# A change to a kernel

A Trainium2 kernel in raw Bass. Each change is traced through the code before it is run; then its result is given, and at the end why.

## The inputs

From the reference program:

~~~python
D_MODEL = 1024
BATCH = 1
SEQ = 128
DEPTH = 1
DEC_BATCH = 1
DEC_SEQ = 2048
PAST_LEN = 128
GRID_W = 64
D_MIX = D_MODEL
D_ATT = D_MIX // 2
D_CONV = D_MIX - D_ATT
HEAD_DIM = 64
V_DIM = 2 * HEAD_DIM
N_ATT_HEADS = D_ATT // V_DIM
CONV_W = 3
ROPE_FREQS = HEAD_DIM // 4
ROPE_BASE = 10000.0
Q_BLOCK = 128
EPS = 1e-6
SPLITS = (D_ATT, D_ATT, D_ATT, D_ATT, D_CONV, D_CONV, D_CONV, D_CONV)
D_IN = sum(SPLITS)
kernel_name = "hymba_diffattn_shortconv_dit_step"
_drawn_inputs = setup_inputs
def setup_inputs(seed: int = 0) -> dict:
    key = jax.random.key(seed)
    ks = jax.random.split(key, 20)
    f = jnp.float32
    nrm = lambda k, s, sc: jax.random.normal(k, s, f) * sc
    return {
        "x_prompt": nrm(ks[0], (BATCH, SEQ, D_MODEL), 1.0),
        "x_sample": nrm(ks[1], (DEC_BATCH, DEC_SEQ, D_MODEL), 1.0),
        "cache_k": nrm(ks[2], (DEC_BATCH, DEPTH, PAST_LEN, N_ATT_HEADS, 2, HEAD_DIM), 1.0),
        "cache_v": nrm(ks[3], (DEC_BATCH, DEPTH, PAST_LEN, N_ATT_HEADS, V_DIM), 1.0),
        "c": nrm(ks[4], (DEC_BATCH, D_MODEL), 1.0),
        "c_ctx": nrm(ks[5], (D_MODEL,), 1.0),
        "norm_w": 1.0 + nrm(ks[6], (DEPTH, D_MODEL), 0.02),
        "w_ada": nrm(ks[7], (DEPTH, D_MODEL, 3 * D_MODEL), 0.5 * D_MODEL ** -0.5),
        "b_ada": nrm(ks[8], (DEPTH, 3 * D_MODEL), 0.02),
        "w_in": nrm(ks[9], (DEPTH, D_MODEL, D_IN), D_MODEL ** -0.5),
        "q_norm_w": 1.0 + nrm(ks[10], (DEPTH, HEAD_DIM), 0.02),
        "k_norm_w": 1.0 + nrm(ks[11], (DEPTH, HEAD_DIM), 0.02),
        "lambda_q1": nrm(ks[12], (DEPTH, HEAD_DIM), 0.1),
        "lambda_k1": nrm(ks[13], (DEPTH, HEAD_DIM), 0.1),
        "lambda_q2": nrm(ks[14], (DEPTH, HEAD_DIM), 0.1),
        "lambda_k2": nrm(ks[15], (DEPTH, HEAD_DIM), 0.1),
        "subln_w": 1.0 + nrm(ks[16], (DEPTH, V_DIM), 0.02),
        "conv_w": nrm(ks[17], (DEPTH, CONV_W, D_CONV), CONV_W ** -0.5),
        "conv_b": nrm(ks[18], (DEPTH, D_CONV), 0.02),
        "w_out": nrm(ks[19], (DEPTH, D_MIX, D_MODEL), D_MIX ** -0.5),
    }
def setup_inputs(seed=0):
    import zlib
    import numpy as np
    out = dict(_drawn_inputs(seed))
    spreads = {}
    factors = {'cache_k': 8.0,
     'cache_v': 8.0,
     'norm_w': 2.843,
     'q_norm_w': 8.0,
     'k_norm_w': 2.739,
     'lambda_q1': 8.0,
     'lambda_k1': 4.597,
     'lambda_q2': 64.0,
     'lambda_k2': 8.0,
     'subln_w': 64.0,
     'conv_b': 26.682}
    for name, (base, spread) in spreads.items():
        noise = np.random.default_rng([zlib.crc32(name.encode()), seed]).standard_normal(out[name].shape)
        drawn = base * np.exp(spread * noise) if base else spread * noise
        out[name] = __import__('jax').numpy.asarray(drawn.astype(out[name].dtype))
    for name, factor in factors.items():
        out[name] = (out[name] * factor).astype(out[name].dtype)
    return out
~~~

## The kernel

This version passes the check below. Parts that the changes do not touch are left out, as marked.

~~~python
import math
from contextlib import ExitStack
import numpy as np
import concourse.bass as bass
from concourse import mybir
F32 = mybir.dt.float32
F32R = mybir.dt.float32r
ALU = mybir.AluOpType
ACT = mybir.ActivationFunctionType
AX = mybir.AxisListType
P = 128
D = 1024
DJ = D // P
SAMPLE, PROMPT, CACHE = 2048, 128, 128
T = SAMPLE + PROMPT
KEYS = SAMPLE + CACHE
KCOLS = KEYS + PROMPT
H = 4
HD = 64
N = 512
TG = T // N
GROUPS = [(g * N, N) for g in range(TG)] + [(SAMPLE, PROMPT)]
NG = len(GROUPS)
XG = 256
XGROUPS = [(g * XG, XG) for g in range(SAMPLE // XG)] + [(SAMPLE, PROMPT)]
KT = KEYS // P
TILES = T // P
EPS = 1e-6
LAM_INIT = 0.8 - 0.6 * math.exp(-0.3 * 0)
BANKS = 5
QK_UNITS = 2 * NG
CV = 5
CV_UNITS = CV * NG
QT = SAMPLE // P
ITS = H * QT // 4
TGROUPS = [(0, 4), (4, 4), (8, 4), (12, 4), (16, 1)]
PIECES = [(0, 1024), (1024, SAMPLE), (SAMPLE, KEYS)]
S_COMB, S_TR, S_PV, S_OUT = 2, 3, 5, 7
NT = H * QT
def wait(eng, sem, value):
    if isinstance(value, int) and value <= 0:
        return
    eng.wait_ge(sem, value)
def hymba_layer(nc, a):
    spill = {}
    for name, shape in (("k", [H, 2, P, KCOLS]), ("q", [H, 2, P, T]), ("v", [H, P, KT + 1, 2, P]),
                        ("ga", [H, P, T]), ("cv", [H, 2, P, T]), ("att", [H, P, T])):
        spill[name] = nc.dram_tensor(f"spill_{name}", shape, F32, kind="Internal").ap()
    ctx = ExitStack()
    with ctx:
        def sb(name, shape, dt=F32, c=ctx):
            return c.enter_context(nc.sbuf_tensor(name, shape, dt))
        def sem(name):
            return ctx.enter_context(nc.semaphore(name))
        ps = ctx.enter_context(nc.psum_tensor("ps", [P, 8, N], F32))
# ... lines 56 to 62 left out
        sc = sb("sc", [P, DJ, 2])
# ... lines 64 to 84 left out
            e0 = sb("e0", [P, 4, KEYS], F32, bctx)
            e1 = sb("e1", [P, 2, KEYS], F32, bctx)
            at = sb("at", [P, 2, 2, KT, 2 * P], F32R, bctx)
            atto = sb("atto", [P, 2, 2 * P], F32, bctx)
            stt = sb("stt", [P, 2, 8, 6], F32, bctx)
# ... lines 90 to 118 left out
        def useq(tg):
            c0, n = GROUPS[tg]
            return (up, 0, n) if tg == TG else (ub, c0, n)
# ... lines 122 to 164 left out
        s_ctx = sem("s_ctx")
        mx_done = sem("mx_done")
        mxc_done = sem("mxc_done")
        gm_done = sem("gm_done")
        exp_done = sem("exp_done")
        expc_done = sem("expc_done")
        d_done = sem("d_done")
        f_done = sem("f_done")
        fz_done = sem("fz_done")
        den_done = sem("den_done")
        rden_done = sem("rden_done")
        rl_done = sem("rl_done")
        coef_done = sem("coef_done")
        e1_done = sem("e1_done")
        a_ready = sem("a_ready")
        t_mm = sem("t_mm")
        t_hi = sem("t_hi")
        t_lo = sem("t_lo")
        pv_mm = sem("pv_mm")
        att_evac = sem("att_evac")
        att_stored = [sem(f"att_stored{i}") for i in range(2)]
        c_raw = [sem(f"c_raw{i}") for i in range(2)]
        c_whi = sem("c_whi")
        c_wlo = sem("c_wlo")
        c_at = sem("c_at")
# ... lines 190 to 203 left out
        V_UNITS = TILES
        QK0 = V_UNITS
        CV0 = V_UNITS + H * QK_UNITS
        ALL = CV0 + H * CV_UNITS
        XN = len(XGROUPS)
        CHUNKS = 32
        QKC, CVC = 4, 12
        CV_SLOT = [4, 1, 2, 3, 0]
        CV_RAW = [0, 1, 0, 1, 0]
        def f32(ap):
            return ap.bitcast(F32)
        def r32(ap):
            return ap.bitcast(F32R)
        def trbank(g):
            cnt = TGROUPS[g][1]
            return ps[:, 5 + g % 2, 0:cnt * P] if g < 4 else ps[:, 4, 2 * P:(2 + cnt) * P]
        @block.sync
        def _(sp):
            def load_w(c, buf):
                sp.dma_start(raw[:, buf], a["w_in"][c]).then_inc(s_raw[buf], 16)
# ... lines 224 to 232 left out
            for hf in range(6):
                wait(sp, mod_mm, hf - 1)
                sp.dma_start(wad[:, hf % 2], a["w_ada"][4 * hf:4 * hf + 4].rearrange("n p j c -> p n j c"))\
                    .then_inc(s_wada[hf % 2], 16)
# ... lines 237 to 317 left out
            def load_q(t, head, col):
                for ver in range(2):
                    for hl in range(2):
                        half = HD * (hl ^ ver)
                        sp.dma_start(f32(qb[half:half + HD, t, ver]),
                                     spill["q"][head, hl, :, col:col + P].rearrange("(m d) t -> d m t", m=2))\
                            .then_inc(s_q[t], 16)
            def load_k(head):
                for hl in range(2):
                    sp.dma_start(f32(kb[HD * hl:HD * hl + HD, head % 2]),
                                 spill["k"][head, hl, :, 0:KEYS].rearrange("(m d) t -> d m t", m=2)).then_inc(s_k, 16)
            def load_v(head, part):
                j0, j1 = (0, 9) if part == 0 else (9, KT)
                sp.dma_start(f32(vb[:, j0:j1]), spill["v"][head, :, j0:j1]).then_inc(s_v[part], 16)
# ... lines 332 to 345 left out
            for it in range(ITS):
                head = it // 4
                for t in range(4):
# ... lines 349 to 357 left out
                    if it + 1 < ITS:
                        load_q(t, (it + 1) // 4, ((it + 1) % 4) * 4 * P + t * P)
            sp.wait_ge(pv_mm, NT)
            sp.wait_ge(att_evac, NT // 2)
            for i in range(2):
                sp.wait_ge(att_stored[i], 16 * ITS)
            sp.wait_ge(pr_a, 3)
            sp.wait_ge(aux_stored, 16 * (1 + H + H * NG + 1))
            def loads(tg):
                c0, n = GROUPS[tg]
                par = tg % 2
                wait(sp, c_lo, 4 * tg)
                sp.dma_start(atr[:, :, 0:n], spill["att"][:, :, c0:c0 + n].rearrange("h p t -> p h t")).then_inc(c_at, 16)
                sp.dma_start(gar[:, :, 0:n], spill["ga"][:, :, c0:c0 + n].rearrange("h p t -> p h t")).then_inc(c_at, 16)
                wait(sp, o_mm, DJ * (tg - 1))
                for hl in range(2):
                    sp.dma_start(f32(mix[:, par, hl, H:DJ, 0:n]),
                                 spill["cv"][:, hl, :, c0:c0 + n].rearrange("f p t -> p f t")).then_inc(c_mix[par], 16)
                wait(sp, o_used, DJ * (tg - 1))
                sp.dma_start(xr[:, par, :, 0:n], a["xT"][:, :, c0:c0 + n]).then_inc(c_x[par], 16)
            def load_wo(n):
                wait(sp, c_wlo, n - 1)
                sp.dma_start(worw[:, n % 2], a["w_out"][n]).then_inc(c_raw[n % 2], 16)
            load_wo(0)
# ... lines 382 to 395 left out
        def _(pool):
            pool.memset(eps[:], EPS).then_inc(zr_ready, 1)
            pool.memset(lamc[:, 0:1], 1.0).then_inc(p_t1, 1)
            pool.wait_ge(s_rope, 16)
            with pool.Fori(0, H) as h:
                for u in range(QK_UNITS):
                    c0, n = GROUPS[u % NG]
                    k = QK_UNITS * h + u
                    if u == NG:
                        pool.wait_ge(aux_stored, 16 * (h + 2))
                    pool.wait_ge(z_used, QK0 + k + 1)
                    pool.wait_ge(lo_ready, 2 + k)
                    pool.tensor_tensor(qt1[:, 0:n], qzn[:, 0:n], cosT[:, c0:c0 + n], ALU.mult).then_inc(p_t1, 1)
                    pool.wait_ge(sh_ready, k + 1)
                    pool.tensor_tensor(qt2[:, 0:n], qt2[:, 0:n], sinT[:, c0:c0 + n], ALU.mult).then_inc(p_t2, 1)
                    pool.wait_ge(p_t1, 1 + k + 1)
                    pool.wait_ge(p_t2, k + 1)
                    pool.tensor_tensor(qt1[:, 0:n], qt1[:, 0:n], qt2[:, 0:n], ALU.add).then_inc(zr_ready, 1)
            def bc(x):
                return x.rearrange("p (m o) -> p m o", o=1).to_broadcast([P, 2, 3])
            def three(x):
                return x.rearrange("p (m c) -> p m c", m=2)
            def factors(n, b):
                pool.wait_ge(f_done, n + 1)
                pool.tensor_tensor(stt[:, b, 4, :], stt[:, b, 3, :], stt[:, b, 1, :], ALU.mult).then_inc(fz_done, 1)
                pool.wait_ge(rden_done, n + 1)
                pool.tensor_tensor(stt[:, b, 6, 2:4], stt[:, b, 6, 0:2], lamc[:, :], ALU.mult).then_inc(rl_done, 1)
                pool.wait_ge(rl_done, n + 1)
                pool.tensor_tensor(three(stt[:, b, 7, :]), three(stt[:, b, 3, :]), bc(stt[:, b, 6, 2:4]), ALU.mult)\
                    .then_inc(coef_done, 1)
                pool.wait_ge(coef_done, n + 1)
                for c, (k0, k1) in enumerate(PIECES):
                    pool.tensor_tensor(e1[:, b, k0:k1], e1[:, b, k0:k1],
                                       stt[:, b, 7, 3 + c:4 + c].to_broadcast([P, k1 - k0]), ALU.mult)\
                        .then_inc(e1_done, 1)
            def diffs(n, b):
                pool.wait_ge(gm_done, n + 1)
                pool.tensor_tensor(three(stt[:, b, 2, :]), bc(stt[:, b, 5, 2:4]), three(stt[:, b, 0, :]), ALU.subtract)\
                    .then_inc(d_done, 1)
            for t in range(4):
                diffs(t, t % 2)
                factors(t, t % 2)
            with pool.Fori(1, ITS) as it:
                for t in range(4):
                    diffs(4 * it + t, t % 2)
                    factors(4 * it + t, t % 2)
        @block.tensor
        def _(pe):
            def sums(k, n, lhsT, parts, bank):
                pe.wait_ge(sq_ready, k + 1)
                wait(pe, std_ready, k - 1)
                for j, part in enumerate(parts):
                    mm = pe.matmul(ps[:, bank, 0:n], lhsT, part, start=(j == 0), stop=(j == len(parts) - 1))
                mm.then_inc(sum_mm, 1)
            def passes(out, slot_of, rhs_of):
                todo = [(0, 0), (0, 1), (1, 0)]
                for i, (l, r) in enumerate((l, r) for _ in range(1) for l, r in todo):
                    for j in range(DJ):
                        mm = pe.matmul(out, slot_of(l, j), rhs_of(r, j),
                                       start=(i == 0 and j == 0), stop=(i == 2 and j == DJ - 1))
                mm.then_inc(z_mm, 1)
            pe.wait_ge(s_const, 48)
            sums(0, XG, ones, [xsq[:, j, :] for j in range(DJ)], 5)
            pe.wait_ge(sc_ready, 1)
            for hf in range(6):
                pe.wait_ge(s_wada[hf % 2], 16 * (hf // 2 + 1))
                for i in range(4):
                    for j in range(DJ):
                        mm = pe.matmul(ps[:, 7, 2 * (4 * hf + i):2 * (4 * hf + i) + 2], wad[:, hf % 2, i, j], sc[:, j],
                                       start=(j == 0), stop=(j == DJ - 1))
                mm.then_inc(mod_mm, 1)
            for g in range(XN):
# ... lines 468 to 473 left out
                for t in range(2 * g, min(2 * g + 2, TILES)):
                    wait(pe, z_used, t - 4)
                    passes(ps[:, t % BANKS, :], lambda l, j: hT[:, l, j, t * P:(t + 1) * P],
                           lambda r, j: w[:, 0:4, r, j, :])
# ... lines 478 to 507 left out
            for h in range(H):
                mm = pe.transpose(ps[:, 5, h * P:(h + 1) * P], e0[:, 0, h * P:(h + 1) * P], ident)
            mm.then_inc(pr_mm, 1)
            pe.wait_ge(pr_v, 8)
            for h in range(H):
                for i, (l, r) in enumerate(((0, 0), (0, 1), (1, 0))):
                    mm = pe.matmul(ps[:, 7, h * P:(h + 1) * P], vp[:, h, l], at[:, 1, r, h, 0:P],
                                   start=(i == 0), stop=(i == 2))
            mm.then_inc(pr_mm, 1)
            pe.wait_ge(pr_a, 3)
            def transposes(n, t, g):
                j0, cnt = TGROUPS[g]
                if g == 0:
                    pe.wait_ge(a_ready, 3 * (n + 1))
                wait(pe, t_lo, 5 * n + g - 1 if g in (2, 3) else 5 * n if g == 4 else 5 * (n - 1) + g + 3)
                for i in range(cnt):
                    mm = pe.transpose(trbank(g)[:, i * P:(i + 1) * P], e0[:, t, (j0 + i) * P:(j0 + i + 1) * P], ident)
                mm.then_inc(t_mm, 1)
            def product(b, half, part):
                js = (range(0, 9), range(9, KT))[half]
                todo = [(j, l, r) for j in js for l, r in ((0, 0), (0, 1), (1, 0))]
                cut = [0] + [len(todo) * i // 3 for i in range(4)] if half == 0 else [len(todo) * i // 4 for i in range(5)]
                for i in range(cut[part], cut[part + 1]):
                    j, l, r = todo[i]
                    mm = pe.matmul(ps[:, 7, b * 2 * P:(b + 1) * 2 * P], vb[:, j, l], at[:, b, r, j, :],
                                   start=(half == 0 and i == 0), stop=(half == 1 and i == len(todo) - 1))
                if part == 3:
                    mm.then_inc(pv_mm, 1)
            def scores(it, t, out, m, k0, k1):
                for ver in range(2):
                    for c0 in range(k0, k1, N):
                        c1 = min(c0 + N, k1)
                        keys = kb[:, 0, m, c0:c1] if isinstance(it, int) else \
                            kb[:, bass.ds((it // 4) % 2, 1), m, c0:c1].rearrange("p o t -> p (o t)")
                        mm = pe.matmul(out[:, c0 - k0:c1 - k0], qb[:, t, ver, m], keys, start=(ver == 0), stop=(ver == 1))
                return mm
            def step(it, t, sc=True, tr=True, pv=True):
                n = 4 * it + t
                for p in range(4):
                    if sc:
                        if p == 0:
                            pe.wait_ge(s_q[t], 64 * (it + 1))
                            if t == 0:
                                pe.wait_ge(s_k, 32 * (it // 4 + 1))
                        wait(pe, exp_done, 4 * n + p - 1)
                        pair = ps[:, 2 * (p % 2):2 * (p % 2) + 2, :].rearrange("p c n -> p (c n)")
                        scores(it, t, pair, p // 2, *PIECES[p % 2]).then_inc(s_pair, 1)
                    if pv:
                        half = 1 - t % 2
                        b = 0 if t in (1, 2) else 1
                        if p == 1 - half:
                            pe.wait_ge(s_v[half], 16 * ((it + (2 if t == 0 else 3)) // 4))
                            if half == 0:
                                pe.wait_ge(t_lo, 5 * (n - 4) + 3)
                                wait(pe, att_evac, 2 * it - (2 if t == 1 else 1))
                            else:
                                pe.wait_ge(t_lo, 5 * (n - 4))
                        product(b, half, p)
                    if tr:
                        transposes(n - S_TR, (t - S_TR) % 4, p)
                    if sc and p == 1:
                        wait(pe, expc_done, n)
                        wait(pe, t_lo, 5 * (n - S_TR))
                        scores(it, t, ps[:, 4, 0:P], 0, SAMPLE, KEYS)
                        scores(it, t, ps[:, 4, P:2 * P], 1, SAMPLE, KEYS).then_inc(s_ctx, 1)
                    if tr and p == 3:
                        if sc:
                            pe.wait_ge(expc_done, n + 1)
                        transposes(n - S_TR, (t - S_TR) % 4, 4)
            for it in range(2):
                for t in range(4):
                    n = 4 * it + t
                    step(it, t, tr=n >= S_TR, pv=n >= S_PV)
            with pe.Fori(2, ITS) as it:
                for t in range(4):
                    step(it, t)
            for n in range(NT, NT + S_PV):
                step(n // 4, n % 4, sc=False, tr=n < NT + S_TR)
            def csums(k, n):
                pe.wait_ge(c_sq, k + 1)
                wait(pe, c_std, k - 1)
                pe.matmul(ps[:, 6 + k % 2, 0:n], ones, csq[:, 0:n], start=True, stop=True).then_inc(c_sum, 1)
            for h in range(H):
                csums(h, GROUPS[0][1])
            for tg in range(NG):
                c0, n = GROUPS[tg]
                for o in range(DJ):
# ... lines 595 to 597 left out
                    if o == 0:
                        pe.wait_ge(c_mix[tg % 2], 32 * (tg // 2 + 1))
                    wait(pe, o_used, k - 3)
                    for half, js in ((0, range(H, DJ)), (1, range(H))):
                        if o == 0 and half == 1:
                            pe.wait_ge(c_lo, H * (tg + 1))
                        for i, (l, r) in enumerate(((0, 0), (0, 1), (1, 0))):
                            for j in js:
                                mm = pe.matmul(ps[:, k % 4, 0:n], wo[:, l, o, j], mix[:, tg % 2, r, j, 0:n],
                                               start=(half == 0 and i == 0 and j == H),
                                               stop=(half == 1 and i == 2 and j == H - 1))
                    mm.then_inc(o_mm, 1)
# ... lines 610 to 612 left out
        def _(act):
            act.wait_ge(s_const, 48)
            act.activation(sc[:].rearrange("p j v -> p (j v)"), c_in, ACT.Silu).then_inc(sc_ready, 1)
            act.wait_ge(lam_ch, 2)
            act.activation(lamt[:, 2:4], lamt[:, 0:2], ACT.Exp).then_inc(lam_e, 1)
            act.wait_ge(s_craw, 16)
            act.activation(r32(vhi), vraw, ACT.Copy).then_inc(hi_ready, 1)
            def w_split(c, buf, slot, ordinal):
                act.wait_ge(s_raw[buf], 16 * (ordinal + 1))
                act.activation(w[:, slot, 0], raw[:, buf], ACT.Copy).then_inc(w_hi, 1)
            def v_hi(t):
                act.wait_ge(z_mm, t + 1)
                act.wait_ge(stored, 32 * (2 + t))
                act.activation(r32(vhi), ps[:, t % BANKS, :], ACT.Copy).then_inc(hi_ready, 1)
            def x_square(g):
                n = XGROUPS[g][1]
                act.wait_ge(s_x[g % 2], 16 * (g // 2 + 1))
                wait(act, sum_mm, g)
                if g == 0:
                    act.wait_ge(lo_ready, 2)
                act.activation(xsq[:, :, 0:n], xs[:, g % 2, :, 0:n], ACT.Square).then_inc(sq_ready, 1)
            act.wait_ge(s_craw, 32)
            act.wait_ge(stored, 32)
            act.activation(r32(vhi), vraw, ACT.Copy).then_inc(hi_ready, 1)
            x_square(0)
            for g in range(XN):
                c0, n = XGROUPS[g]
                v = 0 if c0 < SAMPLE else 1
                act.wait_ge(sum_mm, g + 1)
                wait(act, rstd_ready, g)
                if g == 0:
                    act.wait_ge(zr_ready, 1)
# ... lines 645 to 666 left out
            with act.Fori(0, H) as h:
                for u in range(QK_UNITS + 2):
# ... lines 669 to 674 left out
                    if 1 <= u <= QK_UNITS:
# ... lines 676 to 678 left out
                        act.activation(qrs[:, 0:n], ps[:, 5 + (XN + u - 1) % 2, 0:n], ACT.Sqrt,
                                       scale=1.0 / HD, bias=eps[:]).then_inc(std_ready, 1)
                    if u == 1:
                        act.wait_ge(z_mm, QK0 + QK_UNITS * h)
# ... lines 683 to 686 left out
                    if u >= 2:
                        n = GROUPS[(u - 2) % NG][1]
                        act.wait_ge(zr_ready, 1 + k - 1)
                        act.wait_ge(stored, 32 * (2 + V_UNITS) + 32 * (k - 2))
                        act.activation(r32(qhi[:, 0:n]), qt1[:, 0:n], ACT.Copy).then_inc(hi_ready, 1)
            act.wait_ge(lo_ready, 2 + H * QK_UNITS)
            def conv(f, last):
                for s in range(1, CV):
                    act.wait_ge(z_mm, CV0 + CV_UNITS * f - 4 + s)
                    w_split(0, CV_RAW[s], CV_SLOT[s], {1: 6 + 2 * f, 2: 7 + 3 * f, 3: 7 + 2 * f, 4: 8 + 3 * f}[s])
                for tg in range(NG):
                    n = GROUPS[tg][1]
                    for s in range(2):
                        act.wait_ge(z_mm, CV0 + CV_UNITS * f + CV * tg + s + 1)
                        act.wait_ge(z_used, CV0 + CV_UNITS * f + CV * (tg - 1) + s + 1)
                        act.activation(sig[:, s, 0:n], ps[:, (CV0 + s) % BANKS, 0:n], ACT.Sigmoid).then_inc(sig_ready, 1)
                if not last:
                    w_split(0, 0, CV_SLOT[0], 9 + 3 * f)
            with act.Fori(0, H - 1) as f:
                conv(f, False)
            conv(H - 1, True)
            act.wait_ge(pr_v, 2)
            act.activation(e1[:, 0, 0:2 * H * P], e1[:, 0, 0:2 * H * P], ACT.Exp).then_inc(pr_a, 1)
            act.wait_ge(pr_mm, 2)
            act.activation(at[:, 1, 0, 0:H, 0:P], ps[:, 5, :].rearrange("p (h t) -> p h t", h=H), ACT.Copy)\
                .then_inc(pr_a, 1)
            act.wait_ge(pr_mm, 3)
            act.activation(atto[:].rearrange("p b t -> p (b t)"), ps[:, 7, :], ACT.Copy).then_inc(pr_a, 1)
            act.wait_ge(pr_a, 3)
            act.dma_start(spill["att"][:, :, SAMPLE:T].rearrange("h p t -> p h t"),
                          atto[:].rearrange("p b (c t) -> p (b c) t", c=2)).then_inc(aux_stored, 16)
            act.wait_ge(aux_stored, 16 * (1 + H + H * NG + 1))
            def tr_hi(n, t, g):
                j0, cnt = TGROUPS[g]
                act.wait_ge(t_mm, 5 * n + g + 1)
                if g == 0 and t % 2 == 0:
                    wait(act, pv_mm, n - 2)
                act.activation(at[:, t // 2, 0, j0:j0 + cnt, (t % 2) * P:(t % 2 + 1) * P],
                               trbank(g).rearrange("p (j q) -> p j q", j=cnt), ACT.Copy).then_inc(t_hi, 1)
            def step(it, t, sc=True, tr=True, out=True):
                n = 4 * it + t
                b = t % 2
                for p in range(4):
                    m, c = p // 2, p % 2
                    if sc and p == 3:
                        act.wait_ge(mxc_done, n + 1)
                        wait(act, a_ready, 3 * (n - 1))
                        for mc in range(2):
                            dst = e0[:, t] if mc == 0 else e1[:, b]
                            em = act.activation(dst[:, SAMPLE:KEYS], ps[:, 4, mc * P:(mc + 1) * P], ACT.Exp,
                                                bias=stt[:, b, 0, 3 * mc + 2:3 * mc + 3],
                                                accum_out=stt[:, b, 1, 3 * mc + 2:3 * mc + 3])
                        em.then_inc(expc_done, 1)
                    if sc:
                        act.wait_ge(mx_done, 4 * n + p + 1)
                        if p == 0:
                            wait(act, t_mm, 5 * (n - 3))
                        if p == 2:
                            wait(act, a_ready, 3 * (n - 1) - 2)
                        dst = e0[:, t] if m == 0 else e1[:, b]
                        act.activation(dst[:, c * 1024:(c + 1) * 1024],
                                       ps[:, 2 * c:2 * c + 2, :].rearrange("p c n -> p (c n)"), ACT.Exp,
                                       bias=stt[:, b, 0, 3 * m + c:3 * m + c + 1],
                                       accum_out=stt[:, b, 1, 3 * m + c:3 * m + c + 1]).then_inc(exp_done, 1)
                    if out and p == 0:
                        pb = 1 if t == 1 else 0
                        pair = 2 * it - (3 if t == 1 else 2)
                        act.wait_ge(pv_mm, n - S_PV)
                        wait(act, att_stored[pb], 16 * (it - (2 if t == 1 else 1)))
                        act.activation(atto[:, pb], ps[:, 7, pb * 2 * P:(pb + 1) * 2 * P], ACT.Copy).then_inc(att_evac, 1)
                        act.wait_ge(att_evac, pair + 1)
                        u = it - (2 if t == 1 else 1)
                        q0 = (u % 4) * (4 * P) + pb * 2 * P
                        if isinstance(it, int):
                            dst = spill["att"][u // 4, :, q0:q0 + 2 * P]
                        else:
                            dst = spill["att"][bass.ds(u // 4, 1), :, bass.ds(q0, 2 * P)].rearrange("o p t -> (o p) t")
                        act.dma_start(dst, atto[:, pb]).then_inc(att_stored[pb], 16)
                    if tr:
                        tr_hi(n - S_TR, (t - S_TR) % 4, p)
                        if p == 3:
                            tr_hi(n - S_TR, (t - S_TR) % 4, 4)
                if sc:
                    act.wait_ge(d_done, n + 1)
                    act.activation(stt[:, b, 3, :], stt[:, b, 2, :], ACT.Exp).then_inc(f_done, 1)
            for it in range(3):
                for t in range(4):
                    n = 4 * it + t
                    step(it, t, tr=n >= S_TR, out=n >= S_OUT and t % 2 == 1)
            with act.Fori(3, ITS) as it:
                for t in range(4):
                    step(it, t, out=t % 2 == 1)
            for n in range(NT, NT + S_OUT - 1):
                step(n // 4, n % 4, sc=False, tr=n < NT + S_TR, out=n % 2 == 1)
            def wo_hi(n):
                act.wait_ge(c_raw[n % 2], 16 * (n // 2 + 1))
                act.activation(wo[:, 0, n], worw[:, n % 2], ACT.Copy).then_inc(c_whi, 1)
            def norm(tg, h):
                n = GROUPS[tg][1]
                k = H * tg + h
                if h == 0:
                    act.wait_ge(c_at, 32 * (tg + 1))
                wait(act, c_sum, k)
                act.activation(csq[:, 0:n], atr[:, h, 0:n], ACT.Square).then_inc(c_sq, 1)
                act.wait_ge(c_sum, k + 1)
                wait(act, c_rs, k)
                act.activation(cstd[:, 0:n], ps[:, 6 + k % 2, 0:n], ACT.Sqrt, scale=1.0 / P, bias=eps[:])\
                    .then_inc(c_std, 1)
                act.wait_ge(c_y2, k + 1)
                wait(act, o_mm, DJ * (tg - 1))
                act.activation(mix[:, tg % 2, 0, h, 0:n], cy[:, 0:n], ACT.Copy).then_inc(c_hi, 1)
            wo_hi(0)
            wo_hi(1)
# ... lines 800 to 808 left out
        def _(dve):
# ... lines 810 to 818 left out
            dve.wait_ge(lam_ch, 6)
            dve.tensor_scalar(lamc[:, 1:2], lamt[:, 4:5], -LAM_INIT, None, ALU.add).then_inc(lam_ch, 1)
            def cache_lo(i):
                dve.wait_ge(hi_ready, i + 1)
                dve.tensor_tensor(r32(vlo), vraw, vhi, ALU.subtract).then_inc(lo_ready, 1)
            cache_lo(0)
            cache_lo(1)
            def w_split(c, buf, slot):
                dve.wait_ge(w_hi, c + 1)
                dve.tensor_tensor(w[:, slot, 1], raw[:, buf], f32(w[:, slot, 0]), ALU.subtract).then_inc(w_lo, 1)
            def v_lo(t):
                dve.wait_ge(hi_ready, 2 + t + 1)
                dve.tensor_tensor(r32(vlo), ps[:, t % BANKS, :], vhi, ALU.subtract).then_inc(z_used, 1)
            for g in range(XN):
# ... lines 833 to 835 left out
                dve.wait_ge(std_ready, g + 1)
                wait(dve, xn_ready, g)
                dve.reciprocal(xrstd[:, 0:n], xstd[:, 0:n]).then_inc(rstd_ready, 1)
                dve.wait_ge(rstd_ready, g + 1)
# ... lines 840 to 842 left out
                if g == 0:
# ... lines 844 to 847 left out
                    dve.wait_ge(mod_ch, 1)
                    dve.tensor_scalar(mult[:], mod[:, 8:16], 1.0, None, ALU.add).then_inc(mod_ch, 1)
                    dve.wait_ge(mod_ch, 2)
                    dve.tensor_tensor(mult[:], mult[:], norm_w.rearrange("p (n o) -> p n o", o=1).to_broadcast([P, DJ, 2]),
# ... lines 852 to 901 left out
            def conv_group(f, tg):
# ... lines 903 to 905 left out
                def wcol(i):
                    return cw[:, i:i + 1]
                dve.wait_ge(cvc, base)
                dve.tensor_scalar(cc_[:, 0:n], seq[:, o:o + n], wcol(0), wcol(3), ALU.mult, ALU.add).then_inc(cvc, 1)
                for i in (1, 2):
                    dve.wait_ge(cvc, base + i)
                    dve.scalar_tensor_tensor(cc_[:, 0:n], seq[:, o + i:o + i + n], wcol(i), cc_[:, 0:n],
                                             ALU.mult, ALU.add).then_inc(cvc, 1)
                dve.wait_ge(cvc, base + 3)
                dve.tensor_tensor(cc_[:, 0:n], cc_[:, 0:n], gcb[:, c0:c0 + n], ALU.mult).then_inc(cvc, 1)
# ... lines 916 to 954 left out
            def maps(x):
                return x.rearrange("p (m t) -> p m t", m=2 * H)
            def wide(x):
                return x.rearrange("p (m o) -> p m o", o=1).to_broadcast([P, 2 * H, P])
# ... lines 959 to 964 left out
            dve.wait_ge(pr_a, 1)
            dve.tensor_reduce(stp[:, 1], maps(ep), AX.X, ALU.add).then_inc(pr_v, 1)
            dve.wait_ge(pr_v, 3)
            dve.reciprocal(stp[:, 2], stp[:, 1]).then_inc(pr_v, 1)
# ... lines 969 to 975 left out
            eh = ep.rearrange("p (h m t) -> p h m t", h=H, m=2)
            dve.tensor_tensor(e0[:, 0, 0:H * P].rearrange("p (h t) -> p h t", h=H), eh[:, :, 0], eh[:, :, 1], ALU.add)\
                .then_inc(pr_v, 1)
            dve.wait_ge(pr_a, 2)
            dve.tensor_tensor(at[:, 1, 1, 0:H, 0:P], ps[:, 5, :].rearrange("p (h t) -> p h t", h=H),
                              f32(at[:, 1, 0, 0:H, 0:P]), ALU.subtract).then_inc(pr_v, 1)
            def tr_lo(n, t, g):
                j0, cnt = TGROUPS[g]
                dve.wait_ge(t_hi, 5 * n + g + 1)
                cols = slice((t % 2) * P, (t % 2 + 1) * P)
                dve.tensor_tensor(at[:, t // 2, 1, j0:j0 + cnt, cols], trbank(g).rearrange("p (j q) -> p j q", j=cnt),
                                  f32(at[:, t // 2, 0, j0:j0 + cnt, cols]), ALU.subtract).then_inc(t_lo, 1)
            def combine(n, t, c):
                k0, k1 = PIECES[c]
                dve.wait_ge(e1_done, 3 * n + c + 1)
                dve.scalar_tensor_tensor(e0[:, t, k0:k1], e0[:, t, k0:k1], stt[:, t % 2, 7, c:c + 1],
                                         e1[:, t % 2, k0:k1], ALU.mult, ALU.add).then_inc(a_ready, 1)
            def step(it, t, sc=True, den=True, comb=True, tr=True, tr_last=True):
                n = 4 * it + t
                b = t % 2
                for p in range(4):
                    m, c = p // 2, p % 2
                    if sc:
                        dve.wait_ge(s_pair, 4 * n + p + 1)
                        if p == 0:
                            wait(dve, coef_done, n - 1)
                        dve.tensor_reduce(stt[:, b, 0, 3 * m + c:3 * m + c + 1],
                                          ps[:, 2 * c:2 * c + 2, :].rearrange("p c n -> p (c n)"), AX.X, ALU.max,
                                          negate=True).then_inc(mx_done, 1)
                    if p == 0 and tr_last:
                        tr_lo(n - 1 - S_TR, (t - 1 - S_TR) % 4, 3)
                        tr_lo(n - 1 - S_TR, (t - 1 - S_TR) % 4, 4)
                    if p == 0 and den:
                        dve.wait_ge(fz_done, n)
                        dve.tensor_reduce(stt[:, 1 - b, 5, 0:2], stt[:, 1 - b, 4, :].rearrange("p (m c) -> p m c", m=2),
                                          AX.X, ALU.add).then_inc(den_done, 1)
                        dve.wait_ge(den_done, n)
                        dve.reciprocal(stt[:, 1 - b, 6, 0:2], stt[:, 1 - b, 5, 0:2]).then_inc(rden_done, 1)
                    if p == 3 and sc:
                        dve.wait_ge(mxc_done, n + 1)
                        dve.wait_ge(mx_done, 4 * n + 4)
                        dve.tensor_reduce(stt[:, b, 5, 2:4], stt[:, b, 0, :].rearrange("p (m c) -> p m c", m=2), AX.X,
                                          ALU.min).then_inc(gm_done, 1)
                    if p > 0 and tr:
                        tr_lo(n - S_TR, (t - S_TR) % 4, p - 1)
                    if p < 3 and comb:
                        combine(n - S_COMB, (t - S_COMB) % 4, p)
                    if sc and p == 2:
                        dve.wait_ge(s_ctx, n + 1)
                        dve.tensor_reduce(stt[:, b, 0, 2:6:3], ps[:, 4, 0:2 * P].rearrange("p (m k) -> p m k", m=2), AX.X,
                                          ALU.max, negate=True).then_inc(mxc_done, 1)
            for t in range(4):
                step(0, t, den=t >= 1, comb=t >= S_COMB, tr=t >= S_TR, tr_last=t > S_TR)
            with dve.Fori(1, ITS) as it:
                for t in range(4):
                    step(it, t)
            for n in range(NT, NT + S_TR + 1):
                step(n // 4, n % 4, sc=False, den=n == NT, comb=n < NT + S_COMB, tr=n < NT + S_TR)
            def wo_lo(n):
                dve.wait_ge(c_whi, n + 1)
                dve.tensor_tensor(wo[:, 1, n], worw[:, n % 2], f32(wo[:, 0, n]), ALU.subtract).then_inc(c_wlo, 1)
# ... lines 1037 to 1058 left out
            for tg in range(NG):
                c0, n = GROUPS[tg]
                v = 0 if tg < TG else 1
                for o in range(DJ):
                    k = DJ * tg + o
                    dve.wait_ge(o_mm, k + 1)
                    if o == 0:
                        dve.wait_ge(c_x[tg % 2], 16 * (tg // 2 + 1))
                    wait(dve, o_st[o % 4], 16 * (2 * tg + o // 4))
                    dve.scalar_tensor_tensor(yo[:, o % 4, 0:n], ps[:, k % 4, 0:n], mod[:, 16 + o, v:v + 1],
                                             xr[:, tg % 2, o, 0:n], ALU.mult, ALU.add).then_inc(o_used, 1)
                    if o % 2 and tg + 1 < NG:
                        if o == 1:
# ... lines 1072 to 1088 left out
def _constants():
    blk = np.zeros((P, P), np.float32)
    blk[:HD, :HD] = blk[HD:, HD:] = 1.0
    return np.stack([np.eye(P, dtype=np.float32), np.ones((P, P), np.float32), blk], axis=1)
def kernel(**inputs):
# ... lines 1094 to 1096 left out
    def cols(v):
        return np.ascontiguousarray(v.reshape(-1, P).T)
# ... lines 1099 to 1101 left out
    q0, k0, v0, ga0, cb0, cc0, ch0, gc0 = range(0, 32, 4)
# ... lines 1103 to 1107 left out
    small = np.concatenate([
        cols(x["norm_w"][0]), np.tile(x["q_norm_w"][0], 2)[:, None], np.tile(x["k_norm_w"][0], 2)[:, None],
# ... lines 1110 to 1129 left out
    aps = {k[3:]: nc.dram_tensor(k, v.shape, mybir.dt.from_np(v.dtype), kind="ExternalInput").ap()
           for k, v in arrays.items()}
    for name, shape in (("y", [DJ, P, T]), ("new_k", [H, P, PROMPT]), ("new_v", [P, H * P])):
        aps[name] = nc.dram_tensor(f"out_{name}", shape, F32, kind="ExternalOutput").ap()
# ... lines 1134 to 1141 left out
~~~

## The check

Each version is built for the chip and then run in the instruction-level simulator with its race detector on. The run must end, and the outputs must be finite and agree with the reference within bounds. A version can fail by a data race, a semaphore race, a deadlock, NaN or inf, wrong values, a read of memory that it has not written, or a refusal by the build. The simulator fills memory that was never written with NaN and refuses most reads of bytes that still belong to an earlier tile.

## Change 1, to the kernel above

~~~diff
--- before.py
+++ after.py
@@ -176,7 +176,9 @@
         rl_done = sem("rl_done")
         coef_done = sem("coef_done")
         e1_done = sem("e1_done")
+        e0_done = sem("e0_done")
         a_ready = sem("a_ready")
+        a1_ready = sem("a1_ready")
         t_mm = sem("t_mm")
         t_hi = sem("t_hi")
         t_lo = sem("t_lo")
@@ -415,7 +417,8 @@
                 return x.rearrange("p (m o) -> p m o", o=1).to_broadcast([P, 2, 3])
             def three(x):
                 return x.rearrange("p (m c) -> p m c", m=2)
-            def factors(n, b):
+            def factors(n, t):
+                b = t % 2
                 pool.wait_ge(f_done, n + 1)
                 pool.tensor_tensor(stt[:, b, 4, :], stt[:, b, 3, :], stt[:, b, 1, :], ALU.mult).then_inc(fz_done, 1)
                 pool.wait_ge(rden_done, n + 1)
@@ -424,21 +427,25 @@
                 pool.tensor_tensor(three(stt[:, b, 7, :]), three(stt[:, b, 3, :]), bc(stt[:, b, 6, 2:4]), ALU.mult)\
                     .then_inc(coef_done, 1)
                 pool.wait_ge(coef_done, n + 1)
-                for c, (k0, k1) in enumerate(PIECES):
+                for c in (0, 2, 1):
+                    k0, k1 = PIECES[c]
                     pool.tensor_tensor(e1[:, b, k0:k1], e1[:, b, k0:k1],
                                        stt[:, b, 7, 3 + c:4 + c].to_broadcast([P, k1 - k0]), ALU.mult)\
                         .then_inc(e1_done, 1)
+                pool.wait_ge(e1_done, 3 * (n + 1))
+                pool.wait_ge(e0_done, n + 1)
+                pool.tensor_tensor(e0[:, t, k0:k1], e0[:, t, k0:k1], e1[:, b, k0:k1], ALU.add).then_inc(a1_ready, 1)
             def diffs(n, b):
                 pool.wait_ge(gm_done, n + 1)
                 pool.tensor_tensor(three(stt[:, b, 2, :]), bc(stt[:, b, 5, 2:4]), three(stt[:, b, 0, :]), ALU.subtract)\
                     .then_inc(d_done, 1)
             for t in range(4):
                 diffs(t, t % 2)
-                factors(t, t % 2)
+                factors(t, t)
             with pool.Fori(1, ITS) as it:
                 for t in range(4):
                     diffs(4 * it + t, t % 2)
-                    factors(4 * it + t, t % 2)
+                    factors(4 * it + t, t)
         @block.tensor
         def _(pe):
             def sums(k, n, lhsT, parts, bank):
@@ -518,7 +525,8 @@
             def transposes(n, t, g):
                 j0, cnt = TGROUPS[g]
                 if g == 0:
-                    pe.wait_ge(a_ready, 3 * (n + 1))
+                    pe.wait_ge(a_ready, 2 * (n + 1))
+                    pe.wait_ge(a1_ready, n + 1)
                 wait(pe, t_lo, 5 * n + g - 1 if g in (2, 3) else 5 * n if g == 4 else 5 * (n - 1) + g + 3)
                 for i in range(cnt):
                     mm = pe.transpose(trbank(g)[:, i * P:(i + 1) * P], e0[:, t, (j0 + i) * P:(j0 + i + 1) * P], ident)
@@ -541,7 +549,7 @@
                             kb[:, bass.ds((it // 4) % 2, 1), m, c0:c1].rearrange("p o t -> p (o t)")
                         mm = pe.matmul(out[:, c0 - k0:c1 - k0], qb[:, t, ver, m], keys, start=(ver == 0), stop=(ver == 1))
                 return mm
-            def step(it, t, sc=True, tr=True, pv=True):
+            def step(it, t, sc=True, tr=True, tr_last=True, pv=True):
                 n = 4 * it + t
                 for p in range(4):
                     if sc:
@@ -552,6 +560,10 @@
                         wait(pe, exp_done, 4 * n + p - 1)
                         pair = ps[:, 2 * (p % 2):2 * (p % 2) + 2, :].rearrange("p c n -> p (c n)")
                         scores(it, t, pair, p // 2, *PIECES[p % 2]).then_inc(s_pair, 1)
+                    if p == 0 and tr_last:
+                        if sc:
+                            pe.wait_ge(expc_done, n)
+                        transposes(n - 1 - S_TR, (t - 1 - S_TR) % 4, 4)
                     if pv:
                         half = 1 - t % 2
                         b = 0 if t in (1, 2) else 1
@@ -570,19 +582,15 @@
                         wait(pe, t_lo, 5 * (n - S_TR))
                         scores(it, t, ps[:, 4, 0:P], 0, SAMPLE, KEYS)
                         scores(it, t, ps[:, 4, P:2 * P], 1, SAMPLE, KEYS).then_inc(s_ctx, 1)
-                    if tr and p == 3:
-                        if sc:
-                            pe.wait_ge(expc_done, n + 1)
-                        transposes(n - S_TR, (t - S_TR) % 4, 4)
             for it in range(2):
                 for t in range(4):
                     n = 4 * it + t
-                    step(it, t, tr=n >= S_TR, pv=n >= S_PV)
+                    step(it, t, tr=n >= S_TR, tr_last=n > S_TR, pv=n >= S_PV)
             with pe.Fori(2, ITS) as it:
                 for t in range(4):
                     step(it, t)
             for n in range(NT, NT + S_PV):
-                step(n // 4, n % 4, sc=False, tr=n < NT + S_TR)
+                step(n // 4, n % 4, sc=False, tr=n < NT + S_TR, tr_last=n <= NT + S_TR)
             def csums(k, n):
                 pe.wait_ge(c_sq, k + 1)
                 wait(pe, c_std, k - 1)
@@ -723,14 +731,14 @@
                     wait(act, pv_mm, n - 2)
                 act.activation(at[:, t // 2, 0, j0:j0 + cnt, (t % 2) * P:(t % 2 + 1) * P],
                                trbank(g).rearrange("p (j q) -> p j q", j=cnt), ACT.Copy).then_inc(t_hi, 1)
-            def step(it, t, sc=True, tr=True, out=True):
+            def step(it, t, sc=True, scale=True, tr=True, tr_last=True, out=True):
                 n = 4 * it + t
                 b = t % 2
                 for p in range(4):
                     m, c = p // 2, p % 2
                     if sc and p == 3:
                         act.wait_ge(mxc_done, n + 1)
-                        wait(act, a_ready, 3 * (n - 1))
+                        wait(act, a_ready, 2 * (n - 1))
                         for mc in range(2):
                             dst = e0[:, t] if mc == 0 else e1[:, b]
                             em = act.activation(dst[:, SAMPLE:KEYS], ps[:, 4, mc * P:(mc + 1) * P], ACT.Exp,
@@ -742,12 +750,16 @@
                         if p == 0:
                             wait(act, t_mm, 5 * (n - 3))
                         if p == 2:
-                            wait(act, a_ready, 3 * (n - 1) - 2)
+                            wait(act, a_ready, 2 * (n - 1) - 1)
+                        if p == 3:
+                            wait(act, a1_ready, n - 1)
                         dst = e0[:, t] if m == 0 else e1[:, b]
                         act.activation(dst[:, c * 1024:(c + 1) * 1024],
                                        ps[:, 2 * c:2 * c + 2, :].rearrange("p c n -> p (c n)"), ACT.Exp,
                                        bias=stt[:, b, 0, 3 * m + c:3 * m + c + 1],
                                        accum_out=stt[:, b, 1, 3 * m + c:3 * m + c + 1]).then_inc(exp_done, 1)
+                    if p == 0 and tr_last:
+                        tr_hi(n - 1 - S_TR, (t - 1 - S_TR) % 4, 4)
                     if out and p == 0:
                         pb = 1 if t == 1 else 0
                         pair = 2 * it - (3 if t == 1 else 2)
@@ -764,20 +776,24 @@
                         act.dma_start(dst, atto[:, pb]).then_inc(att_stored[pb], 16)
                     if tr:
                         tr_hi(n - S_TR, (t - S_TR) % 4, p)
-                        if p == 3:
-                            tr_hi(n - S_TR, (t - S_TR) % 4, 4)
+                    if p == 1 and scale:
+                        act.wait_ge(coef_done, n)
+                        k0, k1 = PIECES[1]
+                        act.activation(e0[:, (t - 1) % 4, k0:k1], e0[:, (t - 1) % 4, k0:k1], ACT.Copy,
+                                       scale=stt[:, 1 - b, 7, 1:2]).then_inc(e0_done, 1)
                 if sc:
                     act.wait_ge(d_done, n + 1)
                     act.activation(stt[:, b, 3, :], stt[:, b, 2, :], ACT.Exp).then_inc(f_done, 1)
             for it in range(3):
                 for t in range(4):
                     n = 4 * it + t
-                    step(it, t, tr=n >= S_TR, out=n >= S_OUT and t % 2 == 1)
+                    step(it, t, scale=n >= 1, tr=n >= S_TR, tr_last=n > S_TR, out=n >= S_OUT and t % 2 == 1)
             with act.Fori(3, ITS) as it:
                 for t in range(4):
                     step(it, t, out=t % 2 == 1)
             for n in range(NT, NT + S_OUT - 1):
-                step(n // 4, n % 4, sc=False, tr=n < NT + S_TR, out=n % 2 == 1)
+                step(n // 4, n % 4, sc=False, scale=n == NT, tr=n < NT + S_TR, tr_last=n <= NT + S_TR,
+                     out=n % 2 == 1)
             def wo_hi(n):
                 act.wait_ge(c_raw[n % 2], 16 * (n // 2 + 1))
                 act.activation(wo[:, 0, n], worw[:, n % 2], ACT.Copy).then_inc(c_whi, 1)
@@ -987,7 +1003,7 @@
                                   f32(at[:, t // 2, 0, j0:j0 + cnt, cols]), ALU.subtract).then_inc(t_lo, 1)
             def combine(n, t, c):
                 k0, k1 = PIECES[c]
-                dve.wait_ge(e1_done, 3 * n + c + 1)
+                dve.wait_ge(e1_done, 3 * n + (1 if c == 0 else 2))
                 dve.scalar_tensor_tensor(e0[:, t, k0:k1], e0[:, t, k0:k1], stt[:, t % 2, 7, c:c + 1],
                                          e1[:, t % 2, k0:k1], ALU.mult, ALU.add).then_inc(a_ready, 1)
             def step(it, t, sc=True, den=True, comb=True, tr=True, tr_last=True):
@@ -1004,22 +1020,23 @@
                                           negate=True).then_inc(mx_done, 1)
                     if p == 0 and tr_last:
                         tr_lo(n - 1 - S_TR, (t - 1 - S_TR) % 4, 3)
-                        tr_lo(n - 1 - S_TR, (t - 1 - S_TR) % 4, 4)
                     if p == 0 and den:
                         dve.wait_ge(fz_done, n)
                         dve.tensor_reduce(stt[:, 1 - b, 5, 0:2], stt[:, 1 - b, 4, :].rearrange("p (m c) -> p m c", m=2),
                                           AX.X, ALU.add).then_inc(den_done, 1)
                         dve.wait_ge(den_done, n)
                         dve.reciprocal(stt[:, 1 - b, 6, 0:2], stt[:, 1 - b, 5, 0:2]).then_inc(rden_done, 1)
+                    if p > 0 and tr:
+                        tr_lo(n - S_TR, (t - S_TR) % 4, p - 1)
                     if p == 3 and sc:
                         dve.wait_ge(mxc_done, n + 1)
                         dve.wait_ge(mx_done, 4 * n + 4)
                         dve.tensor_reduce(stt[:, b, 5, 2:4], stt[:, b, 0, :].rearrange("p (m c) -> p m c", m=2), AX.X,
                                           ALU.min).then_inc(gm_done, 1)
-                    if p > 0 and tr:
-                        tr_lo(n - S_TR, (t - S_TR) % 4, p - 1)
-                    if p < 3 and comb:
+                    if p in (0, 2) and comb:
                         combine(n - S_COMB, (t - S_COMB) % 4, p)
+                    if p == 0 and tr_last:
+                        tr_lo(n - 1 - S_TR, (t - 1 - S_TR) % 4, 4)
                     if sc and p == 2:
                         dve.wait_ge(s_ctx, n + 1)
                         dve.tensor_reduce(stt[:, b, 0, 2:6:3], ps[:, 4, 0:2 * P].rearrange("p (m k) -> p m k", m=2), AX.X,
~~~

### Trace

1. Hunks in order.
- New semaphores `e0_done` and `a1_ready`.
- Pool `factors`: scales `e1` pieces in order 0, 2, 1, then adds piece 1 of `e1` into `e0[:, t]` and raises `a1_ready`.
- PE `transposes`: g 0 waits `a_ready` 2(n+1) and `a1_ready` n+1.
- PE `step`: group 4 (bank 4, columns 2P:3P) moves from p 3 to p 0 of the next step, under `tr_last`.
- ACT `step`: new `a_ready`/`a1_ready` thresholds, `tr_hi` group 4 moved likewise, and a new in-place Copy with scale on `e0` piece 1.
- DVE: combine only for c 0 and 2, `tr_lo(…, 4)` after combine 0, and `tr_lo` at p 3 ahead of `gm_done`.

2. Pool add. After the loop over `(0, 2, 1)`, `k0, k1` hold `PIECES[1]` = 1024..2048. For n=0 it waits `e1_done` 3 (its own three multiplies) and `e0_done` 1. Operands are SBUF float32, legal for Pool. Does ACT produce `e0_done` n+1 for tile n? ACT step n+1 scales `e0[:, (t - 1) % 4]`, from step 1 to step 64, giving 64 increments for 64 tiles. The counts agree.

3. ACT scale at step n, p 1. It waits `coef_done` n, the coefficients of tile n-1, and uses `stt[:, 1 - b, 7, 1:2]`: map 0, piece 1, the other parity. That slot is rewritten by factors(n+1), which follows the Pool wait on `e0_done` n. The scaled bytes were written by the Exp of step n-1, p 1. The chain is `coef_done` n, `f_done` n, `d_done` n, `gm_done` n, `mx_done` 4n, `s_pair` 4n, and PE's wait for `exp_done` 4n-2, which counts that Exp. A [128,1] scale pointer is an ordinary ACTIVATE operand in the Trainium skill's page "ScalarE: Activation LUTs".

4. Can that wait deadlock? `coef_done` n needs `rden_done` n from DVE step n, p 0, which needs `fz_done` n, hence `f_done` n at the end of ACT step n-1. Pool reaches factors(n-1) only after the add of tile n-2, which needs `e0_done` n-1 from ACT step n-1, p 1. Every edge points backwards, with nothing circular.

5. Reuse of `e1`. At ACT step n, tile n-2 holds the same parity. Piece 0 waits `a_ready` 2(n-1)-1, which is combine(n-2, 0). The context waits 2(n-1), which is combine(n-2, 2). Piece 1 waits `a1_ready` n-1, the Pool add of tile n-2. For n=10 these are 17, 18 and 9, each the exact count. Combine's `e1_done` thresholds 3n+1 and 3n+2 match the multiply order 0, 2, 1.

6. Reuse of `e0`. The Exp of step n waits `t_mm` 5(n-3), all groups of tile n-4. Group 4 of that tile is now issued at PE step n, p 0, after the scores. PE needs there only `expc_done` n and `t_lo` 5(n-4), both from step n-1. ACT therefore advances, and its `tr_hi(n-4, 4)` feeds `tr_lo(n-4, 4)` at DVE step n, p 0. The PE context scores at p 1 then get `t_lo` 5(n-3). No cycle arises.

7. Transposes and products. g 0 waits for two combines and one add of its tile, so every 128-column block is finished. The order of `t_mm`, `t_hi` and `t_lo` is still g 0..4 of one tile, then the next. Half 1 of the product (blocks 9..16) waits `t_lo` 5(n-4), covering tile n-5; for n=10 that is tile 5, the second of pair 4, 5. Group 4 is included.

8. DVE p 3: `tr_lo(n-3, 2)` needs `tr_hi` g 2 from ACT p 2, which does not need `gm_done` n+1. The move is harmless.

9. Bank 4 in the steady part. It carries context scores in columns 0:2P and group 4 in 2P:3P. The page "PSUM — Partial Sum Buffer" says two engines in one bank and quadrant collide even at disjoint columns. At step n, PE waits `expc_done` n before the moved transpose; ACT's context Exp of tile n-1 is then done, and it followed `mxc_done` n. With n=10 the wait is 10, covering tile 9. Both readers are covered.

10. Bank 4 in the drain. The last part calls `step(…, sc=False, …, tr_last=n <= NT + S_TR)` from n=64. Its guard is `if sc: pe.wait_ge(expc_done, n)`, so at n=64 that wait is absent. The transpose of tile 60, group 4, then writes bank 4. Is tile 63's context, put there at PE step 63, p 1, read out by then?

11. Candidate waits on the PE queue before that write:
- Step 64, p 0: only `t_lo` 5·60 = 300, raised by `tr_lo(59, 4)` at DVE step 63, p 0. The product comes after the transpose.
- Step 63, p 3: `exp_done` 4·63+2 = 254, the Exps of p 0 and p 1, both before the context Exp.
- Step 63, p 3, `transposes(60, …, 3)`: `t_lo` 302, raised by `tr_lo(60, 1)` at DVE step 63, p 2.

In DVE's p 2 order that `tr_lo` precedes combine(61, 2) and the context `tensor_reduce` on `ps[:, 4, 0:2 * P]`. Nothing seen by PE follows `mxc_done` 64 or `expc_done` 64. The product of step 63 waits only on `s_v`, older tiles and `att_evac`, and `a_ready`/`a1_ready` are waited for only at g 0.

12. So PE's write of bank 4 is unordered with DVE's maximum and with ACT's two context Exps of tile 63, on the same 128 partitions. In the earlier version the first drain use of group 4 was tile 61 at step 64, p 3, with `t_lo` 5·61 = 305. That count needs `tr_hi(60, 4)`, issued after ACT's context Exp of step 63, and stands after DVE's reduce. Moving the group one step earlier dropped that cover, while `if sc` kept its meaning.

13. Later drain steps: n=65 waits `t_lo` 305 from DVE step 64, after those reads, so only the first drain step is exposed. PE finishes the group 4 transposes at n=67 with tile 63; ACT and DVE also reach group 4 at 67. The drain counts balance, so no hang appears.

14. Weighing. Arithmetic, thresholds and deadlock checks close. The one fault is the missing `expc_done` 64 ahead of the tile 60 group 4 transpose, a PSUM bank conflict in bank 4 among PE, DVE and ACT. The columns differ, so values could stay right where the timing misses; a detector that judges banks by ordering should report it. The forecast is a data race at the start of the drain.

Verdict before the run: it fails with a data race (chance of passing: 14 in 100).

### Result

The version failed with a data race.

~~~text
PsumBankConflict: PSUM bank conflict (core 0): PE WRITE(ps) and the earlier DVE READ(ps) both use PSUM bank 4, partitions 0-31, and nothing orders them: the earlier instruction is DVE instruction #1470 and engine PE is only synchronized with DVE instructions through #1468.
Prior Instruction I-7913 : DVE TensorReduce wait:S[s_ctx]>=R[DVE_tmp_7910] out=[dt.float32@stt_set+50:[[96, 128], [3, 2]]] in=[dt.float32@ps_set+2048:[[4096, 128], [128, 2], [1, 128]]] op=AluOpType.max axis=AxisListType.X negate=True  update:S[mxc_done]++1
Current Instruction I-3999 :  PE Matmult wait:S[t_lo]>=300 out=[dt.float32@ps_set+2304:[[4096, 128], [1, 128]]] in=[dt.float32@cst_set:[[384, 128], [1, 128]], dt.float32@e0_set+2048:[[8704, 128], [1, 128]]] start_tensor_calc=True stop_tensor_calc=True is_transpose=True tile_size=(128, 128) tile_position=(0, 0)  update:S[t_mm]++1
~~~

## Trying a fix

Steps 10 to 12 found this: I-3999 is PE's tile 60 group 4 write, still at `t_lo` 300, and #1470 is DVE's context maximum of tile 63, past #1468. PE must wait for `expc_done` 64 there, and never for more, since ACT raises only `NT`.

~~~diff
--- before.py
+++ after.py
@@ -562,6 +562,5 @@
                         scores(it, t, pair, p // 2, *PIECES[p % 2]).then_inc(s_pair, 1)
                     if p == 0 and tr_last:
-                        if sc:
-                            pe.wait_ge(expc_done, n)
+                        pe.wait_ge(expc_done, n if sc else NT)
                         transposes(n - 1 - S_TR, (t - 1 - S_TR) % 4, 4)
                     if pv:
~~~

`expc_done` 64 follows both context Exps of tile 63, which waited for `mxc_done` 64, so both readers of bank 4 are ordered before PE's write. No cycle: ACT's step 63 needs only PE work already queued and DVE's p 2. At steps 65 to 67 the count stays 64 and is already met. The remaining risk is a second fault in the rewritten drain, hidden until now; the recounted thresholds there balance. Chance of passing: 90 in 100.

The patched version passed the check.

The run confirms that the wait for `expc_done` 64 removes the reported conflict and that the drain still ends with correct values; the patched version was not run on a chip. The patch cures the fault. It gives up PE's freedom to write tile 60's group 4 before tile 63's context is read, and the PE work queued behind that wait is held with it.

One sentence of the try is too narrow: ACT's step 63 does not need only PE and DVE's p 2. Before its context Exps it also waits for Pool's `coef_done` 63. Pool raises that after `f_done` 63 from ACT step 62 and `rden_done` 63 from DVE step 63, p 0, neither of which needs PE's step 64, so there is still no cycle.

## Why change 1 failed

The deciding rule is in the message and in the Trainium skill's PSUM page: two engines in one bank and quadrant must be ordered, whatever the columns. Before the change, tile 60's group 4 ran at step 63 under `expc_done` 64. By that page a chip is harmed if the accesses overlap: `PSUM_COLLISION` and, mostly, wrong data for the reader. Whether they overlap in time was not run.

The trace in hindsight. The forecast was right, and steps 10 to 12 decided it; their counts hold when recounted. One sentence of step 12 is false: the group did not move "one step earlier". As step 1 says, it moved from p 3 to p 0 of the next step, so tile 60's group 4 went from step 63 to step 64, where the guard drops its wait. The verdict does not depend on the direction. The patched version's pass bears out, in the simulator, the deadlock, reuse and count conclusions of steps 2 to 8. Step 13's claim that later drain steps are covered holds by the code: at n = 65 `t_lo` 305 follows `tr_lo(60, 4)` of DVE step 64. The passing run does not test it, because the wait added at n = 64 already covers those steps. Step 12's ACT conflict follows from the code but was not reported by a run; the same wait covers it.

To carry over. When work in a software pipeline moves into the next step, check the first drain step: a wait guarded by "this step has scores" may now have to cover readers from the previous step, which did have scores, and in PSUM disjoint columns do not excuse it where two engines use the same bank and quadrant.
